# A change to a kernel

A Trainium2 kernel in raw Bass. Each change is traced through the code before it is run; then its result is given, and at the end why.

## The inputs

From the reference program:

~~~python
D_MODEL = 1024
BATCH = 1
SEQ = 1024
DEPTH = 2
GLA_HEADS = 4
GLA_DK = 64
GLA_DV = 128
GLA_GATE_RANK = 16
GLA_TAU = 16.0
GLA_CHUNK = 64
MLA_HEADS = 4
MLA_NOPE = 128
MLA_ROPE = 64
MLA_V = 128
MLA_Q_RANK = 256
MLA_KV_RANK = 128
ROPE_THETA = 10000.0
ATTN_BLOCK = 128
D_GLA = GLA_HEADS * GLA_DV
D_MLA = MLA_HEADS * MLA_V
D_MIX = D_GLA + D_MLA
D_FF = 4 * D_MODEL
N_MOD = 6
RMS_EPS = 1e-6
IN_SIZES = (GLA_HEADS * GLA_DK, GLA_HEADS * GLA_DK, D_GLA, D_GLA, GLA_GATE_RANK,
            MLA_Q_RANK, MLA_KV_RANK, MLA_ROPE)
D_IN = sum(IN_SIZES)
DEPTH_2 = 1
HEAD_DIM = 64
D_ATTN = D_MODEL // 2
N_HEADS = D_ATTN // HEAD_DIM
DILATED_GROUPS = ((128, 1), (512, 4), (2048, 16))
N_GROUPS = len(DILATED_GROUPS)
N_QKV = 3 * N_GROUPS * N_HEADS * HEAD_DIM
D_HYENA = D_MODEL // 2
HYENA_ORDER = 2
FILTER_EMB = 33
FILTER_WIDTH = 64
DECAY_TARGET = 1e-2
FAST_DECAY_PCT = 0.3
SLOW_DECAY_PCT = 1.5
N_IN = N_QKV + D_ATTN + 3 * D_HYENA + D_HYENA + 2 * D_MODEL
LN_EPS = 1e-5
def setup_inputs(seed=0):
    out = dict(first_inputs(seed))
    for name, value in second_inputs(seed + 1).items():
        if name != "x":
            out[name + "_2"] = value
    return out
def setup_inputs(seed=0):
    import zlib
    import numpy as np
    out = dict(_drawn_inputs(seed))
    spreads = {}
    factors = {'gla_out_norm': 7.305,
     'q_a_norm': 8.0,
     'kv_a_norm': 8.0,
     'q_norm_nope': 8.0,
     'k_norm_nope': 8.0,
     'q_norm_rope': 8.0,
     'k_norm_rope': 8.0,
     'b_ada_2': 54.908,
     'b_in_2': 64.0,
     'conv_b_2': 64.0,
     'filt_freq_2': 13.216,
     'filt_bias_2': 25.211,
     'w_proj_attn_2': 10.452,
     'b_out_2': 64.0,
     'ln_b_2': 5.907,
     'filt_b2_2': 2.941,
     'filt_b3_2': 4.241}
    for name, (base, spread) in spreads.items():
        noise = np.random.default_rng([zlib.crc32(name.encode()), seed]).standard_normal(out[name].shape)
        drawn = base * np.exp(spread * noise) if base else spread * noise
        out[name] = __import__('jax').numpy.asarray(drawn.astype(out[name].dtype))
    for name, factor in factors.items():
        out[name] = (out[name] * factor).astype(out[name].dtype)
    return out
~~~

## The kernel

This version passes the check below. Parts that the changes do not touch are left out, as marked.

~~~python
import math
from contextlib import ExitStack
from dataclasses import dataclass
import numpy as np
import concourse.bass as bass
from concourse import mybir
from concourse.alu_op_type import AluOpType as ALU
F = mybir.dt.float32
R = mybir.dt.float32r
I32 = mybir.dt.int32
U8 = mybir.dt.uint8
ACT = mybir.ActivationFunctionType
AX = mybir.AxisListType
P = 128
HP = 64
S = 1024
HS = 512
# ... lines 18 to 28 left out
HALF = (slice(0, HS), slice(HS, S))
# ... lines 30 to 33 left out
    at = 0
# ... lines 35 to 59 left out
NVEC = vec_layout()
class Signal:
    every = []
    def __init__(self, sem):
        self.sem, self.n, self.at = sem, 0, {}
        Signal.every.append(self)
    def next(self, *event, by=1):
        self.n += by
        self.at[event] = self.n
        return self.sem, by
# ... lines 70 to 83 left out
def in_order(*parts):
    live = [[next(p), i, p] for i, p in enumerate(parts)]
    while live:
        first = min(live, key=lambda x: x[:2])
        first[0] = next(first[2], None)
        if first[0] is None:
            live.remove(first)
TILE = 11.3
FILTERS = 23.0
# ... lines 93 to 101 left out
def first_tile(at, step=2.4):
    return lambda k: at + step * k
def second_tile(at, step=2.4):
# ... lines 105 to 209 left out
def weight_places():
# ... lines 211 to 213 left out
    place, before, last = [], [], [None, None]
    n = 0
    for j, (key, _) in enumerate(WEIGHTS):
        if key in spare:
            place.append(spare[key])
            before.append(None)
        else:
            place.append(n % 2)
            before.append(last[n % 2])
# ... lines 223 to 225 left out
PLACE, BEFORE = weight_places()
class Memory:
    def __init__(self, nc, top):
        def sb(ctx, name, shape, dt=F):
            return ctx.enter_context(nc.sbuf_tensor(name, shape, dt))
        self.PS = top.enter_context(nc.psum_tensor("PS", [P, 8, HS], F))
        self.X = sb(top, "X", [P, 8, S])
# ... lines 233 to 242 stand in the diff
        self.mod = sb(top, "mod", [P, 120])
        self.mod1 = sb(top, "mod1", [P, 16])
        self.rstat = sb(top, "rstat", [P, 24])
        self.col = sb(top, "col", [P, 3])
        with ExitStack() as c:
            self.hst = sb(c, "hst", [P, S], R)
            self.wph = sb(c, "wph", [P, 2, 2, HS], R)
            self.wpl = sb(c, "wpl", [P, 2, 2, HS], R)
            with ExitStack() as c2:
                self.feat = sb(c2, "feat", [33, S])
                self.h12 = sb(c2, "h12", [P, HS])
# ... lines 254 to 272 left out
        with ExitStack() as mix:
            with ExitStack() as c:
                self.QK = sb(c, "QK", [P, 4, S])
                self.VT = sb(c, "VT", [P, 8, HS])
            self.wol = [sb(mix, "wol0", [P, 4, S], R), sb(mix, "wol1", [P, 4, S], R)]
# ... lines 278 to 281 left out
            with ExitStack() as c:
                hi, lo = sb(c, "hi1", [P, 8, S], R), sb(c, "lo1", [P, 8, S], R)
                self.norm1 = (hi, lo, self.QK, flat[:, 0:S])
                self.rang, self.rk = flat[:, S:S + HS], flat[:, S + HS:2 * S]
                self.rr = self.VT[:, 4:8, :]
                self.vf = sb(c, "vf", [P, 2, S])
                self.qd = sb(c, "qd", [P, S])
                self.kdT = sb(c, "kdT", [P, 7, P])
# ... lines 290 to 295 stand in the diff
                self.wkv = self.VT[:, 6:8, :].rearrange("p a b -> p (a b)")
                self.qp = sb(c, "qp", [P, 2, S])
                self.kp = sb(c, "kp", [P, S])
                self.rope = sb(c, "rope", [P, 2, S])
                self.pb = sb(c, "pb", [P, S + HS])
# ... lines 301 to 305 left out
                self.woh = sb(c, "woh", [P, 4, S], R)
                self.qx = [qx0, sb(c, "qx1", [P, S])]
            with ExitStack() as c:
                sb(c, "gap2", [P, 42, P * 2])
                self.wxh = sb(c, "wxh", [P, 3, S], R)
                self.wxl = sb(c, "wxl", [P, 3, S], R)
# ... lines 312 to 363 left out
def build(nc, D, out):
    Signal.every.clear()
    top = ExitStack()
    with top:
# ... lines 368 to 370 left out
        PS, X, raw, WH, WL, QK, VT = m.PS, m.X, m.raw, m.WH, m.WL, m.QK, m.VT
        ident, ones, vecs, mod, mod1 = m.ident, m.ones, m.vecs, m.mod, m.mod1
# ... lines 373 to 383 left out
        CONST, VECS = signal("const_loaded"), signal("vecs_loaded")
# ... lines 385 to 406 left out
        ML_PE, ML_ACT, ML_DVE = signal("mla_pe"), signal("mla_act"), signal("mla_dve")
# ... lines 408 to 419 left out
        CB_IN = [signal("spectrum_loaded_0"), signal("spectrum_loaded_1")]
        R_IN = [signal("gates_loaded_0"), signal("gates_loaded_1")]
        MG_PE, MG_ACT, MG_DVE = signal("merge_pe"), signal("merge_act"), signal("merge_dve")
        XB_IN, XB2_IN = signal("x_back"), [signal("x_back_2_0"), signal("x_back_2_1")]
        FO_ACT, FO_DVE = signal("wout2_act"), signal("wout2_dve")
        FN_ACT, FN_DVE, OUT = signal("final_act"), signal("final_dve"), signal("out_stored")
        SPARE = m.const[:, :, :].rearrange("p a b -> p (a b)")
        def spare_pe(pe, b, n, x=SPARE):
            for _ in range(n):
                pe.matmul(bank[b], x[:, 0:P], x, start=True, stop=True)
        def spare_norm_pe(pe):
            yield FIRST_BLOCKS - 0.8
            spare_pe(pe, 4, 2)
        def source(key):
            if key[0] == "wout":
                _, l, part, two = key
                return D["wout"][l, 2 * two:2 * two + 2, :, HS * part:HS * part + HS].rearrange("m p k -> p m k")
# ... lines 437 to 445 left out
        def table_low(j):
            key = WEIGHTS[j][0]
            src = D["dft"][1, key[1] * 4 + key[2]] if key[0] == "dft" else D["idft"][1, key[1]]
# ... lines 449 to 451 left out
        PLACES = [(WH[:, i, :], WL[:, i, :]) for i in range(2)] + [(m.wxh[:, i, :], m.wxl[:, i, :]) for i in range(3)]
# ... lines 453 to 469 left out
        def weights_sp(sp):
            for j, (key, _) in enumerate(WEIGHTS):
# ... lines 472 to 476 left out
                sp.dma_start(halves(to) if key[0] == "wout" else to, source(key)).then_inc(*W_RAW[j % 2].next(j, by=16))
                if is_table(j):
                    to, src = table_low(j)
# ... lines 480 to 482 left out
                    sp.dma_start(to[:, :], src).then_inc(*W_RAW[j % 2].next(j, by=16))
        def weights_act(act):
            for j in range(len(WEIGHTS)):
# ... lines 486 to 488 left out
                act.activation(PLACES[PLACE[j]][0], raw[:, j % 2, :], ACT.Copy).then_inc(*W_HI.next(j))
                if is_table(j):
                    act.activation(PLACES[PLACE[j]][1], table_low(j)[0][:, :], ACT.Copy).then_inc(*W_TABLE.next(j))
        def weights_dve(dve):
            for j in range(len(WEIGHTS)):
# ... lines 494 to 497 left out
                high, low = PLACES[PLACE[j]]
                dve.tensor_tensor(low, raw[:, j % 2, :], high.bitcast(F), ALU.subtract).then_inc(*W_LO.next(j))
        def weight_tile(j, k=8):
            return tuple(w.rearrange("p (k m) -> p k m", k=k) for w in PLACES[PLACE[j]])
        def ada_pool(pool):
            for k, (w, j, at) in enumerate(ADA):
# ... lines 504 to 510 left out
                if k == 104:
                    pool.wait_ge(*ADA_DOT[103])
                    pool.dma_start(m.cond[:, :], D["c_2"].partition_broadcast(P)).then_inc(*COND2_IN.next(0, by=16))
# ... lines 514 to 517 left out
                src = D["w_ada"][w, j] if w < 2 else D["w_ada_2"][j] if w == 2 else D["down_rows" if w == 3 else "out_rows"][j]
                pool.dma_start(m.adab[:, k % 2, :], src).then_inc(*ADA_IN[k % 2].next(k, by=16))
# ... lines 520 to 554 left out
        def gate_row_dve(dve, x):
            gate, ready, place, _, _, _ = gate_row(x)
            for hf in range(2):
# ... lines 558 to 561 left out
                for n in range(4):
                    dve.tensor_scalar(place[:, n * P:(n + 1) * P], ident, gate[:, 4 * hf + n:4 * hf + n + 1], None, ALU.mult).then_inc(
                        *GR_DVE.next("diagonal", x, hf))
        def gate_row_pe(pe, x):
            _, _, place, banks, _, _ = gate_row(x)
            for hf in range(2):
                yield gate_row_at(x) + 1.6 + 3.5 * hf
                pe.wait_ge(*GR_DVE["diagonal", x, hf])
                pe.matmul(bank[banks[hf]], ones[:, :], place, start=True, stop=True).then_inc(*GR_PE.next("row", x, hf))
        def gate_row_act(act, x):
            _, _, _, banks, to, free = gate_row(x)
            for hf in range(2):
# ... lines 574 to 576 left out
                act.activation(to[:, HALF[hf]], bank[banks[hf]], ACT.Copy).then_inc(*GR_ACT.next("row", x, hf))
        def setup_sp(sp):
            yield 0.0
            sp.dma_start(m.feat[:, :], D["feat"]).then_inc(*FE_FIRST.next(0, by=16))
            sp.dma_start(m.fw1[:, :], D["fw1"]).then_inc(*FE_FIRST.next(0, by=16))
            sp.dma_start(vecs[:, :], D["vecs"]).then_inc(*VECS.next(0, by=16))
            sp.dma_start(m.cond[:, :], D["c"].partition_broadcast(P)).then_inc(*COND_IN.next(0, by=16))
# ... lines 584 to 590 stand in the diff
            sp.dma_start(m.lmask[:, :, :], D["lmask"]).then_inc(*LM_IN.next(0, by=16))
            for nt in range(8):
                sp.dma_start(m.dec[:, nt, :], D["decay"][nt]).then_inc(*DEC_IN.next(0, by=16))
            for i in range(8):
                sp.dma_start(X[:, i, :], D["xT"][i * P:(i + 1) * P, :]).then_inc(*X_IN.next(0, by=16))
        def setup_pool(pool):
            yield 0.0
            pool.memset(m.ft[:, 0, :], 1.0).then_inc(*FE_POOL.next("ones"))
# ... lines 599 to 604 left out
        def feature_angle(dve, event, x, k, r):
            dve.wait_ge(*FE_DVE.now())
            for n, c in enumerate((C1, C2)):
# ... lines 608 to 611 left out
        def setup_dve(dve):
# ... lines 613 to 630 left out
            dve.wait_ge(*CONST[0])
            feature_low(dve, 1)
        def feature_low(dve, hf):
            rows = slice(64, P)
            dve.wait_ge(*FE_ACT["high", hf])
            dve.tensor_tensor(m.hst[rows, HALF[hf]], m.h3[rows, HALF[hf]], m.hst[rows, HALF[hf]].bitcast(F),
                              ALU.subtract).then_inc(*FE_DVE.next("low", hf))
# ... lines 638 to 641 left out
        def setup_weights_dve(dve):
            for cs in range(2):
# ... lines 644 to 646 left out
                for o in range(2):
                    dve.tensor_tensor(m.wpm[:, cs, o, :], m.w4[:, o, 0, :], m.w4[:, o, 1, :],
                                      ALU.subtract if cs else ALU.add).then_inc(*WPM.next("sum", cs, o))
            for cs in range(2):
                yield (21.5, 38.9)[cs]
                for o in range(2):
                    dve.wait_ge(*FE_ACT["weights", cs, o])
                    dve.tensor_tensor(m.wpl[:, cs, o, :], m.wpm[:, cs, o, :], m.wph[:, cs, o, :].bitcast(F),
                                      ALU.subtract).then_inc(*WPM.next("low", cs, o))
# ... lines 656 to 667 left out
        def setup_act(act):
# ... lines 669 to 673 left out
            for i in range(2):
                yield 12.0 + 7 * i
                act.wait_ge(*FE_DVE["angle", i])
                act.activation(m.h12[:, :], m.fred[:, 1, 0:HS], ACT.Sin, bias=0.0).then_inc(*FE_ACT.next(i))
            for hf in range(2):
# ... lines 679 to 682 left out
                act.activation(m.hst[:, HALF[hf]], m.h3[:, HALF[hf]], ACT.Copy).then_inc(*FE_ACT.next("high", hf))
        def setup_weights_act(act):
            for cs in range(2):
                yield (14.0, 22.5)[cs]
                for o in range(2):
                    act.wait_ge(*WPM["sum", cs, o])
                    act.activation(m.wph[:, cs, o, :], m.wpm[:, cs, o, :], ACT.Copy).then_inc(*FE_ACT.next("weights", cs, o))
        def setup_pe(pe):
            yield 0.0
            early = m.ft[:, 0, :]
            rows = [slice(0, 64), slice(64, P)]
            pe.wait_ge(*FE_POOL["ones"])
            spare_pe(pe, 7, 1, early)
            pe.wait_ge(*FE_FIRST[0])
            for hf in range(2):
                mm = pe.matmul(PS[rows[hf], 0, :], m.fw1[:, :], m.feat[:, HALF[hf]], start=True, stop=True)
            mm.then_inc(*FE_PE.next(0))
            spare_pe(pe, 7, 4, early)
            yield 13.0
            pe.wait_ge(*FE_IN[0])
            pe.wait_ge(*FE_ACT[0])
            for hf in range(2):
                mm = pe.matmul(PS[rows[hf], 1, :], m.fw2[rows[hf], :], m.h12[rows[hf], :], start=True, stop=True)
            mm.then_inc(*FE_PE.next(1))
            spare_pe(pe, 7, 4, early)
            yield 20.5
            pe.wait_ge(*FE_ACT[1])
            for hf in range(2):
                pe.matmul(bank[2 + hf], m.fw3[rows[hf], :], m.h12[rows[hf], :], start=True, stop=True).then_inc(
                    *FE_PE.next(2, hf))
            spare_pe(pe, 7, 4, early)
# ... lines 714 to 716 left out
        def filters_pe(pe):
            for cs, nt, at in FILTER_TICKS:
                yield FILTERS + 12 + at
                par, n4 = nt // 4, nt % 4
                if cs == 0 and nt == 0:
                    pe.wait_ge(*CONST[0])
                    pe.wait_ge(*W4_IN[0])
                    pe.wait_ge(*FE_ACT[2, 0])
                    for o in range(2):
                        pe.matmul(PS[0:1, o, :], m.h3[R64, 0:1], m.w4[R64, o, 0, :], start=True,
                                  stop=True).then_inc(*FI_PE.next("middle", o))
                if cs == 0 and nt in (0, 2):
                    pe.wait_ge(*FE_DVE["low", nt // 2])
                for o in range(2):
                    if nt == 0:
                        pe.wait_ge(*WPM["low", cs, o])
                    if nt > 1 or cs:
                        pe.wait_ge(*FI_DVE["value", (cs, nt - 2, o) if nt > 1 else (0, 6 + nt, o)])
                    tokens = slice(par + 256 * n4, par + 256 * n4 + 255, 2)
                    pe.matmul(filter_bank(nt, o), m.hst[:, tokens], m.wph[:, cs, o, :], start=True, stop=False)
                    pe.matmul(filter_bank(nt, o), m.hst[:, tokens], m.wpl[:, cs, o, :], start=False, stop=True).then_inc(
                        *FI_PE.next(cs, nt, o))
        def filters_dve(dve):
            for cs, nt, at in FILTER_TICKS:
# ... lines 741 to 743 left out
                for o in range(2):
                    s = (2 * nt + o) % 4
                    dve.wait_ge(*FI_PE[cs, nt, o])
                    if 16 * cs + 2 * nt + o > 3:
                        was = (cs, nt - 2, o) if nt > 1 else (0, nt + 6, o)
                        dve.wait_ge(*FI_ACT["high", was])
# ... lines 750 to 782 left out
        def filter_spectra_pe(pe):
            for cs in range(2):
                for mt in range(4):
                    j = TILE_OF["dft", cs, mt][0]
                    wh, wl = weight_tile(j)
                    for nt in range(8):
                        yield filter_tick(cs, mt, nt)
                        par = nt // 4
                        if mt == 0:
                            pe.wait_ge(*FI_DVE["low", (cs, nt, 0)])
                            pe.wait_ge(*FI_POOL["low", (cs, nt, 1)])
                        if nt == 0:
                            pe.wait_ge(*W_TABLE[j])
                        if nt % 4 == 0 and (cs or mt):
                            was = (cs, mt - 1) if mt else (0, 3)
                            pe.wait_ge(*(FI_DVE["sum", was, 1] if par else FI_ACT["even", was, 1]))
                        for w, r in ((wh, m.hh), (wh, m.hl), (wl, m.hh)):
                            for o in range(2):
                                mm = pe.matmul(bank[2 * o + par], w[:, nt, :], r[:, nt, o, :],
                                               start=nt % 4 == 0 and w is wh and r is m.hh,
                                               stop=nt % 4 == 3 and w is wl)
                        if cs == 0 and mt == 3 or nt in (3, 7):
                            mm.then_inc(*W_MM.next(j, nt))
                            W_MM.at[j,] = W_MM.n
# ... lines 807 to 873 left out
        FIRST_SUMS = FILTERS + 93.5
        FIRST_ROOTS = FILTERS + 94.5
        FIRST_BLOCKS = filter_tick(1, 3, 7) + 4.8
        def first_norm_pe(pe):
# ... lines 878 to 882 left out
        def first_norm_act(act):
# ... lines 884 to 954 left out
        def half_norm_pe(pe, l, part):
# ... lines 956 to 1004 left out
        def half_norm_act(act, l, part):
# ... lines 1006 to 1040 left out
        def gemm_by_halves_pe(pe, j, at, hi, lo, b, free, step=1.4):
# ... lines 1042 to 1053 left out
        def gemm_pe(pe, j, at, hi, lo, b, first, free, step=1.4):
# ... lines 1055 to 1091 left out
        def win_first_pe(pe, l):
# ... lines 1093 to 1101 left out
        def win_pe(pe, l):
# ... lines 1103 to 1119 left out
        def win_act(act, l):
# ... lines 1121 to 1186 left out
        def rope_act(act):
            for hf in range(2):
                for x in range(2):
                    yield rope_at(hf) + 6 + 0.5 * x
                    act.wait_ge(*RO_DVE["angle", hf, 1])
                    act.activation(m.rr[:, 2 * hf + x, :], m.rr[:, 2 * hf + x, :], ACT.Sin, bias=0.0).then_inc(
                        *RO_ACT.next(hf, x))
# ... lines 1194 to 1196 left out
        def mixer_table(act, l):
# ... lines 1198 to 1376 left out
        def gla_levels_pe(pe, l):
            for pr in range(2):
                q, k = QK[:, 2 * pr, :], QK[:, 2 * pr + 1, :]
                before = None
                for lv in [7] + list(range(7)):
                    lhs, rhs = (k, q) if lv == 7 else (LEVEL[:, lv % 2, :],) * 2
                    for g4 in range(2):
# ... lines 1384 to 1393 left out
                        for x in range(4):
                            c = slice((4 * g4 + x) * P, (4 * g4 + x + 1) * P)
                            for hd in range(2):
                                rows = slice(64 * hd, 64 * hd + 64)
# ... lines 1398 to 1422 left out
        def gla_outputs_pe(pe, l):
            for pr in range(2):
# ... lines 1425 to 1445 left out
                for u in range(4):
# ... lines 1447 to 1449 left out
                    pe.matmul(bank[2 if u % 2 else 7], ones[:, :], X[:, u % 2, HALF[0]], start=True, stop=True).then_inc(
                        *GL_PE.next("norm", l, 4 * pr + u))
        def gla_exponents_dve(dve, l):
            for pr in range(2):
                for u in range(4):
                    hd, hf = divmod(u, 2)
                    a1, a2 = X[:, u % 2, HALF[0]], X[:, u % 2, HALF[1]]
                    yield unit_norm_at(l, pr) + ((5.8, 6.5, 14.8, 17.4) if pr else (5.8, 8.4, 14.8, 19.2))[u]
                    dve.wait_ge(*GL_ACT["spread", l, 4 * pr + u])
                    dve.scalar_tensor_tensor(out=a1, in0=m.vf[:, hd, HALF[hf]], scalar=0.0, in1=a1, op0=ALU.min,
                                             op1=ALU.subtract).then_inc(*DVE_OWN.next())
                    dve.wait_ge(*DVE_OWN.now())
                    dve.scalar_tensor_tensor(out=a2, in0=a2, scalar=-0.5, in1=a1, op0=ALU.mult, op1=ALU.add).then_inc(
# ... lines 1463 to 1479 left out
        def gla_outputs_act(act, l):
            for pr in range(2):
                for hd in range(2):
                    for g4 in range(2):
                        yield out_at(l, pr) + 4.4 * (2 * hd + g4) + 3.7
                        act.wait_ge(*GL_PE["out", l, pr, hd, g4])
                        act.activation(QK[:, 2 * pr + hd, HALF[g4]], bank[2 if g4 else 7], ACT.Copy).then_inc(
                            *GL_ACT.next("out", l, pr, hd, g4))
        def gla_squares_act(act, l):
            for pr in range(2):
                for u in range(4):
                    hd, hf = divmod(u, 2)
                    a1 = X[:, u % 2, HALF[0]]
# ... lines 1493 to 1498 left out
                    act.activation(a1, QK[:, 2 * pr + hd, HALF[hf]], ACT.Square, bias=0.0).then_inc(
                        *GL_ACT.next("square", l, 4 * pr + u))
        def gla_spread_act(act, l):
            for pr in range(2):
                for u in range(4):
                    hd, hf = divmod(u, 2)
                    a1, a2 = X[:, u % 2, HALF[0]], X[:, u % 2, HALF[1]]
# ... lines 1506 to 1508 left out
                    act.activation(a1, m.vf[:, hd, HALF[hf]], ACT.Abs, bias=0.0).then_inc(*ACT_OWN.next())
                    act.wait_ge(*ACT_OWN.now())
                    act.activation(a1, a1, ACT.Exp, bias=0.0, scale=-1.0).then_inc(*ACT_OWN.next())
# ... lines 1512 to 1515 left out
                    act.activation(a1, a1, ACT.Ln, bias=1.0).then_inc(*GL_ACT.next("spread", l, 4 * pr + u))
# ... lines 1517 to 1544 left out
        def mla_units(l):
# ... lines 1546 to 1581 left out
            for hf in range(2):
                tq.append(put(2 * hf, "norm", hf, src=mq, dst=mq, gain=[vc(f"q_a{l}", i) for i in range(2)], mat=ones, n=256,
                              rows=P, after=None))
# ... lines 1585 to 1605 left out
        def unit_done(l, u):
            sig = ML_ACT if u.kind in ("project", "values") else ML_DVE
            return sig["done", l, u.lane, u.i]
        def bank_left(l, u):
            if u.kind == "newton":
                return ML_DVE["read", l, u.lane, u.i]
            return ML_ACT["rstd", l, u.lane, u.i] if u.kind == "norm" else unit_done(l, u)
        def scratch_left(l, units, i):
            had = [u for u in units[:i] if u.kind in ("norm", "newton", "rotate")]
            return had[-1] if had else None
# ... lines 1616 to 1621 stand in the diff
            sp.dma_start(m.wkv[:, :], D["w_kv_up"][l]).then_inc(*ML_WKV.next(l, by=16))
            yield mixer_at(l) - 0.5
            sp.wait_ge(*W_MM[TILE_OF["win", l, 3][0]])
            sp.dma_start(m.wq[:, :, :], D["w_q_up"][l]).then_inc(*ML_W.next(l, by=16))
            if l == 0:
                sp.wait_ge(*RO_OUT[1])
            for x in range(2):
                sp.dma_start(m.rope[:, x, :], D["sp_rope"][x]).then_inc(*ML_ROPE.next(l, by=16))
        def mla_pe(pe, l, lane):
            units = mla_units(l)[0][lane]
            b = 3 + lane
            for u in units:
                yield u.at + (1 if u.kind in ("norm", "newton") else 0)
                if u.kind in ("copy", "exchange"):
                    continue
                if u.i:
                    pe.wait_ge(*bank_left(l, units[u.i - 1 - (units[u.i - 1].kind in ("copy", "exchange"))]))
# ... lines 1639 to 1644 stand in the diff
                                       stop=x == len(u.src) - 1)
                elif u.kind == "project":
                    pe.wait_ge(*unit_done(l, u.after))
                    pe.wait_ge(*(ML_WKV if len(u.w) == 1 else ML_W)[l])
                    for x, (w, r) in enumerate(zip(u.w, u.rhs)):
                        mm = pe.matmul(bank[b], w, r[:, HALF[u.hf]], start=x == 0, stop=x == len(u.w) - 1)
                elif u.kind == "rotate":
                    pe.wait_ge(*unit_done(l, u.after))
                    mm = pe.matmul(PS[0:u.rows, b, :], m.rotm[0:u.rows, 0:u.rows], u.src[0:u.rows, HALF[u.hf]],
                                   start=True, stop=True)
                else:
                    pe.wait_ge(*unit_done(l, u.after))
                    for x in range(4):
                        ch = 4 * u.hf + x
                        mm = pe.matmul(PS[:, b, x * P:(x + 1) * P], m.mkv[:, ch * P:(ch + 1) * P],
                                       m.wkv[:, HS + u.head * P:HS + (u.head + 1) * P], start=True, stop=True)
                mm.then_inc(*ML_PE.next(l, lane, u.i))
# ... lines 1662 to 1664 left out
        def mla_act(act, l, lane):
# ... lines 1666 to 1668 left out
            for u in units:
                yield u.at + (0 if u.kind in ("norm", "newton") else 0.6 if u.kind == "values" and (u.head, u.hf) == (1, 0) else 1.8)
                if u.kind in ("norm", "newton"):
                    if u.after is not None:
                        act.wait_ge(*unit_done(l, u.after))
                    elif u.rows == 64:
# ... lines 1675 to 1681 left out
                    was = scratch_left(l, units, u.i)
                    if was:
                        act.wait_ge(*unit_done(l, was))
                    elif lane == 3:
# ... lines 1686 to 1691 stand in the diff
                    act.wait_ge(*ML_PE[l, lane, u.i])
                    act.activation(a1, PS[0:u.rows, b, :], ACT.Ln, bias=m.col[0:u.rows, 0:1], scale=1.0 / u.n).then_inc(
                        *ACT_OWN.next())
                    act.wait_ge(*ACT_OWN.now())
                    act.activation(a1, a1, ACT.Exp, bias=0.0, scale=-0.5).then_inc(*ML_ACT.next("rstd", l, lane, u.i))
                    if u.kind == "newton":
                        act.wait_ge(*ML_ACT.now())
                        act.activation(a2, a1, ACT.Square, bias=0.0).then_inc(*ML_ACT.next("again", l, lane, u.i))
                elif u.kind == "project":
                    act.wait_ge(*ML_PE[l, lane, u.i])
                    head_left(act, l, u.head)
                    act.activation(u.dst[:, HALF[u.hf]], bank[b], ACT.Copy).then_inc(*ML_ACT.next("done", l, lane, u.i))
                elif u.kind == "values":
                    act.wait_ge(*ML_PE[l, lane, u.i])
                    head_left(act, l, u.head)
                    act.activation(m.vt[:, u.head % 2, 4 * u.hf:4 * u.hf + 4, :], by_block(bank[b], 4), ACT.Copy).then_inc(
                        *ML_ACT.next("done", l, lane, u.i))
        def mla_dve(dve, l, lane):
            units = mla_units(l)[0][lane]
            b = 3 + lane
            s1, s2 = SCRATCH[lane]
# ... lines 1713 to 1718 stand in the diff
                        dve.scalar_tensor_tensor(out=a2, in0=PS[0:u.rows, b, :], scalar=EPS * u.n, in1=a2, op0=ALU.add,
                                                 op1=ALU.mult).then_inc(*ML_DVE.next("read", l, lane, u.i))
                        dve.wait_ge(*ML_DVE.now())
                        dve.tensor_scalar(a2, a2, -0.5 / u.n, 1.5, ALU.mult, ALU.add).then_inc(*DVE_OWN.next())
                        dve.wait_ge(*DVE_OWN.now())
                        dve.tensor_tensor(a1, a1, a2, ALU.mult).then_inc(*DVE_OWN.next())
                        dve.wait_ge(*DVE_OWN.now())
                    else:
                        dve.wait_ge(*ML_ACT["rstd", l, lane, u.i])
                    for d, x, g in zip(u.dst, u.src, u.gain):
                        step = dve.scalar_tensor_tensor(out=d[0:u.rows, HALF[u.hf]], in0=x[0:u.rows, HALF[u.hf]], scalar=g,
                                                        in1=a1, op0=ALU.mult, op1=ALU.mult)
                    step.then_inc(*ML_DVE.next("done", l, lane, u.i))
                elif u.kind == "rotate":
                    yield u.at + 1
                    x, to = u.src[0:u.rows, HALF[u.hf]], u.dst[0:u.rows, HALF[u.hf]]
                    dve.wait_ge(*ML_PE[l, lane, u.i])
                    dve.wait_ge(*ML_ROPE[l])
                    dve.tensor_tensor(a2, PS[0:u.rows, b, :], m.rope[0:u.rows, 0, HALF[u.hf]], ALU.mult)
                    dve.tensor_tensor(to, x, m.rope[0:u.rows, 1, HALF[u.hf]], ALU.mult).then_inc(*DVE_OWN.next())
                    dve.wait_ge(*DVE_OWN.now())
                    dve.tensor_tensor(to, to, a2, ALU.add).then_inc(*ML_DVE.next("done", l, lane, u.i))
                elif u.kind == "exchange":
# ... lines 1742 to 1744 left out
                    dve.tensor_copy(u.dst[0:64, HALF[u.hf]], u.src[64:128, HALF[u.hf]]).then_inc(
# ... lines 1746 to 1820 left out
        def attend_dve(dve, l, h, qb):
# ... lines 1822 to 1826 left out
            dve.tensor_tensor(s[:, qb * P:w], s[:, qb * P:w], m.negm[:, :], ALU.add).then_inc(*DVE_OWN.next())
# ... lines 1828 to 1838 left out
            if large:
# ... lines 1840 to 1843 left out
                dve.tensor_copy(m.pT[:, 4:qb + 1, :], by_block(PS[:, 1, 0:(qb - 3) * P], qb - 3)).then_inc(
                    *AT_DVE.next("turned", l, h, qb))
        def attend_act(act, l, h, qb):
# ... lines 1847 to 1860 left out
            act.activation(m.pT[:, x0:x0 + n, :], by_block(PS[:, 0 if large else 2, 0:n * P], n), ACT.Copy).then_inc(
# ... lines 1862 to 1864 left out
            act.activation(OM[:, h, qb * P:(qb + 1) * P], PS[:, 7 if large else 1, 0:P], ACT.Copy).then_inc(
# ... lines 1866 to 1869 left out
        def wout_sp(sp, l):
# ... lines 1871 to 1873 left out
            for i in (4, 5, 6, 7):
                sp.dma_start(X[:, i, :], D["sp_x"][i]).then_inc(*XB_IN.next(l, by=16))
            yield unit_norm_at(l, 1)
            sp.wait_ge(*GL_PE["out", l, 1, 1, 1])
            for i in (2, 3):
                sp.dma_start(X[:, i, :], D["sp_x"][i]).then_inc(*XB_IN.next(l, by=16))
            yield unit_norm_at(l, 1) + 21
            sp.wait_ge(*GL_DVE["normed", l, 7])
            for i in (0, 1):
                sp.dma_start(X[:, i, :], D["sp_x"][i]).then_inc(*XB_IN.next(l, by=16))
# ... lines 1884 to 1966 left out
        def wout_sums_dve(dve, l):
            for part in range(2):
                for x in range(16):
# ... lines 1970 to 1977 left out
                    rows = X[:, n, HALF[hf]]
# ... lines 1979 to 2154 left out
        QB = [m.qb0[:, :], X2[:, 0, :]]
# ... lines 2156 to 2158 left out
        MB = [X[:, 3 + g, :] for g in range(3)]
        LB, DN = X[:, 6, :], X[:, 7, :]
# ... lines 2161 to 2177 left out
        def project_act(act):
            for p, tile in enumerate(PROJECTED):
# ... lines 2180 to 2183 left out
                for hf in range(2):
                    yield project_end(p, hf) + 0.1 + 0.2 * hf
                    act.wait_ge(*half_done(TILE_OF["win2", tile][0], hf))
                    if tile < 56:
# ... lines 2188 to 2193 left out
                        dst = (QB[u % 2], m.kb[u % 2][:, 64:64 + S], m.vb[:, 64:64 + S])[n]
# ... lines 2195 to 2293 left out
        def dilated_spread_pe(pe):
            for u in range(12):
                for q in range(-1, 3 if u % 3 == 2 else 0):
# ... lines 2297 to 2303 left out
                    src = LB if q >= 0 else MB[u % 3]
# ... lines 2305 to 2447 left out
        def dilated_spread_act(act):
            for u in range(12):
                g = u % 3
                for q in range(-1, 3 if g == 2 else 0):
# ... lines 2452 to 2459 left out
                    dst = LB if q >= 0 else MB[g]
# ... lines 2461 to 2496 left out
        def rest_dve(dve):
            for n in range(20):
# ... lines 2499 to 2506 left out
                if 4 <= n < 16:
                    j = n - 4
                    pad = m.pad[:, n % 2, :]
                    dst = X[:, j, :] if j < 8 else X2[:, j - 8, :]
# ... lines 2511 to 2521 left out
                dst = Yb[:, n, :] if n < 4 else X2[:, n - 16, :]
# ... lines 2523 to 2844 left out
        def wout2_sp(sp):
            for i in range(8):
# ... lines 2847 to 2851 left out
                sp.dma_start(X[:, i, :], D["sp_x"][i]).then_inc(*XB2_IN[i // 4].next(0, by=16))
# ... lines 2853 to 2887 left out
        def wout2_dve(dve):
# ... lines 2889 to 2894 left out
            for n in range(8):
# ... lines 2896 to 2899 left out
                dve.tensor_tensor(X[:, n, :], X[:, n, :], MEAN, ALU.subtract).then_inc(*FO_DVE.next("shifted", n))
# ... lines 2901 to 2921 left out
        def last_norm_pe(pe):
            for hf in range(2):
# ... lines 2924 to 2927 left out
                pe.matmul(bank[hf], ones[:, :], MERGED_SUM[:, HALF[hf]], start=True, stop=True).then_inc(
# ... lines 2929 to 2935 left out
        def last_norm_act(act):
            for hf in range(2):
                yield wout2_at(1) + 1.0 + 0.1 * hf
                act.wait_ge(*LS_PE["mean", hf])
                act.activation(MEAN[:, HALF[hf]], bank[hf], ACT.Copy, scale=1.0 / S).then_inc(*LS_ACT.next("mean", hf))
            for n in range(7):
# ... lines 2942 to 2948 left out
                act.activation(SQUARE if n else SQUARES, X[:, n, :], ACT.Square, bias=0.0).then_inc(*LS_ACT.next("square", n))
            yield ends_at(0) - 4
            act.preload_act_table_set(EXPLN)
            for hf in range(2):
# ... lines 2953 to 2955 left out
                act.activation(LAST[:, HALF[hf]], X[:, 7, HALF[hf]], ACT.Square, bias=0.0).then_inc(*LS_ACT.next("square", 7, hf))
# ... lines 2957 to 2962 left out
                act.activation(m.ftmp[:, 0, HALF[hf]], y, ACT.Square, bias=0.0).then_inc(*LS_ACT.next("again", hf))
        def last_norm_dve(dve):
            for n in range(1, 7):
                yield wout2_end(n, 1) + 3.2
                dve.wait_ge(*LS_ACT["square", n])
# ... lines 2968 to 2982 left out
        def final_dve(dve):
            for hf in range(2):
                for i in range(8):
# ... lines 2986 to 2988 left out
                    dve.wait_ge(*LS_ACT[("square", i, hf) if i == 7 else ("square", i)])
# ... lines 2990 to 2997 left out
        def final_sp(sp):
            for hf in range(2):
                for i in range(8):
                    yield final_at(hf, i) + 1.8
                    sp.wait_ge(*FN_ACT[i, hf])
                    sp.dma_start(out[i * P:(i + 1) * P, HALF[hf]], X[:, i, HALF[hf]]).then_inc(*OUT.next(0, by=16))
            sp.wait_ge(*OUT[0])
        def per_layer(part, engine):
            return [part(engine, l) for l in range(DEPTH)]
        def sp_program(sp):
            in_order(weights_sp(sp), setup_sp(sp), filter_spectra_sp(sp), rope_sp(sp), *per_layer(win_sp, sp),
                     *per_layer(gla_sp, sp), *per_layer(mla_sp, sp), *per_layer(wout_sp, sp),
                     second_sp(sp), project_sp(sp), merge_sp(sp), wout2_sp(sp), final_sp(sp))
        def blocks(part, engine):
            return [part(engine, l, h, qb) for l in range(DEPTH) for h in range(4) for qb in range(8)]
        def lanes(part, engine):
            return [part(engine, l, lane) for l in range(DEPTH) for lane in range(4)]
# ... lines 3015 to 3021 stand in the diff
                     project_first_pe(pe), project_pe(pe), dilated_values_pe(pe), dilated_pe(pe), dilated_spread_pe(pe), rest_pe(pe), turned_pe(pe), spectrum_pe(pe), inverse_pe(pe),
                     merge_pe(pe), wout2_pe(pe), last_norm_pe(pe))
        def dve_program(dve):
            in_order(weights_dve(dve), ada_dve(dve), setup_dve(dve), setup_weights_dve(dve), setup_cond_dve(dve), filters_dve(dve), filter_spectra_dve(dve),
                     first_squares_dve(dve), *norms(first_norm_dve, half_norm_dve, dve), *per_layer(win_dve, dve), rope_dve(dve),
                     *per_layer(gla_decays_dve, dve), *per_layer(gla_levels_dve, dve), *per_layer(gla_states_dve, dve), *per_layer(gla_exponents_dve, dve),
                     *per_layer(gla_normed_dve, dve), *lanes(mla_dve, dve),
                     *blocks(attend_dve, dve), *per_layer(wout_dve, dve), *per_layer(wout_sums_dve, dve), *per_layer(mlp_dve, dve), *per_layer(last_group_dve, dve), shift_dve(dve), *[gate_row_dve(dve, x) for x in range(2)],
                     dilated_dve(dve), dilated_sums_dve(dve), rest_dve(dve), turned_dve(dve), spectrum_dve(dve), product_dve(dve),
# ... lines 3031 to 3037 stand in the diff
                     project_act(act), dilated_values_act(act), dilated_act(act), dilated_spread_act(act), rest_act(act), turned_act(act),
                     spectrum_act(act), inverse_act(act), merge_act(act), merged_act(act), wout2_act(act), last_norm_act(act), final_act(act))
        def pool_program(pool):
            in_order(ada_pool(pool), setup_pool(pool), filters_pool(pool), *per_layer(gla_pool, pool), product_pool(pool))
# ... lines 3042 to 3054 left out
def two_parts(table):
    part, power = np.frexp(table)
    high = np.ldexp(np.round(part * 2048) / 2048, power)
# ... lines 3058 to 3154 left out
        win.append(tiles(np.concatenate([m, kv, q, gq, gk, gv, go], axis=1)))
# ... lines 3156 to 3175 left out
def kernel(**inputs):
# ... lines 3177 to 3180 left out
    arrays, D = {}, {}
    for name, a in arrange(x).items():
        a = np.ascontiguousarray(a)
        arrays[f"in_{name}"] = a
        D[name] = nc.dram_tensor(f"in_{name}", a.shape, mybir.dt.from_np(a.dtype), kind="ExternalInput").ap()
    for name, shape in SCRATCH.items():
        D[name] = nc.dram_tensor(name, shape, F, kind="Internal").ap()
# ... lines 3188 to 3191 left out
~~~

## The check

Each version is built for the chip and then run in the instruction-level simulator with its race detector on. The run must end, and the outputs must be finite and agree with the reference within bounds. A version can fail by a data race, a semaphore race, a deadlock, NaN or inf, wrong values, a read of memory that it has not written, or a refusal by the build. The simulator fills memory that was never written with NaN and refuses most reads of bytes that still belong to an earlier tile.

## Change 1, to the kernel above

~~~diff
--- before.py
+++ after.py
@@ -233,10 +233,15 @@
         self.raw = sb(top, "raw", [P, 2, S])
         self.WH = sb(top, "WH", [P, 2, S], R)
         self.WL = sb(top, "WL", [P, 2, S], R)
+        with ExitStack() as c:
+            self.adab_r = sb(c, "adab_r", [P, 2, S], R)
+            sb(c, "gap3", [P, NVEC])
+            self.const_r = sb(c, "const_r", [P, 4, P], R)
         self.adab = sb(top, "adab", [P, 2, S])
         self.vecs = sb(top, "vecs", [P, NVEC])
         self.const = sb(top, "const", [P, 4, P])
-        self.ident, self.ones, self.onesbd, self.rotm = (self.const[:, i, :] for i in range(4))
+        self.ident, self.rotm = self.const[:, 0, :], self.const[:, 3, :]
+        self.ones, self.onesbd = (self.const_r[:, i, :].bitcast(F) for i in (1, 2))
         self.negm = sb(top, "negm", [P, P])
         self.lmask = sb(top, "lmask", [P, 8, P], U8)
         self.cond = sb(top, "cond", [P, S])
@@ -290,6 +295,11 @@
                 self.st = sb(c, "st", [P, 7, P])
                 self.wg = sb(c, "wg", [P, 256])
                 self.el = sb(c, "el", [P, 8])
+            with ExitStack() as c:
+                sb(c, "gap5", [P, 9, S])
+                sb(c, "gap6", [P, HS])
+                self.pb_r = sb(c, "pb_r", [P, S + HS], R)
+                self.pT_r = sb(c, "pT_r", [P, 12, P], R)
             with ExitStack() as c:
                 self.wq = sb(c, "wq", [P, 2, 768])
                 qx0 = sb(c, "qx0", [P, S])
@@ -584,7 +594,7 @@
             sp.dma_start(m.fw2[:, :], D["fw2"]).then_inc(*FE_IN.next(0, by=16))
             sp.dma_start(m.fw3[:, :], D["fw3"]).then_inc(*FE_IN.next(0, by=16))
             sp.dma_start(m.w4[:, :, :, :].rearrange("p a b c -> p (a b c)"), D["fw4"]).then_inc(*W4_IN.next(0, by=16))
-            for dst, name in ((ident, "ident"), (ones, "ones"), (m.onesbd, "onesbd"), (m.rotm, "rotm"), (m.negm, "negm")):
+            for dst, name in ((ident, "ident"), (m.const[:, 1, :], "ones"), (m.const[:, 2, :], "onesbd"), (m.rotm, "rotm"), (m.negm, "negm")):
                 sp.dma_start(dst[:, :], D[name]).then_inc(*CONST.next(0, by=16))
             sp.dma_start(m.fso[0:1, 0, :, :], D["fbias"]).then_inc(*FBIAS_IN.next(0, by=16))
             yield 2.0
@@ -1616,6 +1626,15 @@
         SCRATCH = [(m.t1[:, HALF[0]], m.t2[:, HALF[0]]), (m.t1[:, HALF[1]], m.t2[:, HALF[1]]),
                    (m.pb[:, 0:HS], m.pb[:, HS:S])]
         SCRATCH.append(tuple(m.pT[:, 4 * x:4 * x + 4, :].rearrange("p a b -> p (a b)") for x in range(2)))
+        SPLIT = [(m.adab_r[:, 0, HALF[x]], m.adab_r[:, 1, HALF[x]]) for x in range(2)] + [(m.pb_r[:, 0:HS], m.pb_r[:, HS:S])]
+        SPLIT.append(tuple(m.pT_r[:, 4 * x:4 * x + 4, :].rearrange("p a b -> p (a b)") for x in range(2)))
+        def ones_act(act):
+            yield 50.0
+            act.wait_ge(*CONST[0])
+            act.activation(m.const_r[:, 1:3, :], m.const[:, 1:3, :], ACT.Copy).then_inc(*ML_ACT.next("ones"))
+        def ones_pe(pe):
+            yield FIRST_SUMS - 0.1
+            pe.wait_ge(*ML_ACT["ones"])
         def mla_sp(sp, l):
             yield out_at(l, 1) + 18
             sp.wait_ge(*GL_PE["out", l, 1, 1, 1])
@@ -1639,6 +1658,13 @@
                 else:
                     pe.wait_ge(*GL_DVE["picked", l, 1, 6, 1])
                 if u.kind in ("norm", "newton"):
+                    if len(u.src) == 1:
+                        pe.wait_ge(*ML_DVE["rest", l, lane, u.i])
+                        mat = m.const_r[0:u.rows, 2 if u.mat is m.onesbd else 1, 0:u.rows]
+                        for x, a in enumerate(SPLIT[lane]):
+                            mm = pe.matmul(PS[0:u.rows, b, :], mat, a[0:u.rows, :], start=x == 0, stop=x == 1)
+                        mm.then_inc(*ML_PE.next(l, lane, u.i))
+                        continue
                     pe.wait_ge(*ML_ACT["square", l, lane, u.i])
                     for x, a in enumerate(SCRATCH[lane][:len(u.src)]):
                         mm = pe.matmul(PS[0:u.rows, b, :], u.mat[0:u.rows, 0:u.rows], a[0:u.rows, :], start=x == 0,
@@ -1686,6 +1712,8 @@
                         act.wait_ge(*W_MM[TILE_OF["win", l, 3][0]])
                     for x, a in zip(u.src, (s1, s2)):
                         sq = act.activation(a[0:u.rows, :], x[0:u.rows, HALF[u.hf]], ACT.Square, bias=0.0)
+                    if len(u.src) == 1:
+                        sq = act.activation(SPLIT[lane][1][0:u.rows, :], u.src[0][0:u.rows, HALF[u.hf]], ACT.Square, bias=0.0)
                     sq.then_inc(*ML_ACT.next("square", l, lane, u.i))
                     yield u.at + 2
                     a1, a2 = s1[0:u.rows, :], s2[0:u.rows, :]
@@ -1713,6 +1741,12 @@
             for u in units:
                 a1, a2 = s1[0:u.rows, :], s2[0:u.rows, :]
                 if u.kind in ("norm", "newton"):
+                    if len(u.src) == 1:
+                        yield u.at + 0.9
+                        dve.wait_ge(*ML_ACT["square", l, lane, u.i])
+                        high, low = SPLIT[lane][1][0:u.rows, :], SPLIT[lane][0][0:u.rows, :]
+                        dve.tensor_tensor(low, a1, high.bitcast(F), ALU.subtract).then_inc(
+                            *ML_DVE.next("rest", l, lane, u.i))
                     yield u.at + (4 if u.kind == "norm" else 5.4 if u.late else 4.5)
                     if u.kind == "newton":
                         dve.wait_ge(*ML_ACT["again", l, lane, u.i])
@@ -3015,7 +3049,7 @@
         def norms(first, by_halves, engine):
             return [first(engine)] + [by_halves(engine, l, x) for l, x in ((0, 1), (1, 0), (1, 1), (2, 0))]
         def pe_program(pe):
-            in_order(setup_pe(pe), filters_pe(pe), filter_spectra_pe(pe), *norms(first_norm_pe, half_norm_pe, pe), spare_norm_pe(pe), *per_layer(win_first_pe, pe), *per_layer(win_pe, pe),
+            in_order(setup_pe(pe), filters_pe(pe), filter_spectra_pe(pe), ones_pe(pe), *norms(first_norm_pe, half_norm_pe, pe), spare_norm_pe(pe), *per_layer(win_first_pe, pe), *per_layer(win_pe, pe),
                      *per_layer(win_values_pe, pe), *per_layer(gla_decays_pe, pe), *per_layer(gla_levels_pe, pe),
                      *per_layer(gla_outputs_pe, pe), *lanes(mla_pe, pe),
                      *blocks(attend_pe, pe), *per_layer(wout_pe, pe), *per_layer(mlp_first_pe, pe), *per_layer(mlp_pe, pe), *per_layer(last_group_pe, pe), shift_pe(pe), *[gate_row_pe(pe, x) for x in range(2)],
@@ -3031,7 +3065,7 @@
                      spread_inverse_dve(dve), inverse_dve(dve), merge_dve(dve), merged_dve(dve), wout2_dve(dve), merged_sum_dve(dve), last_norm_dve(dve), final_dve(dve))
         def act_program(act):
             in_order(weights_act(act), setup_act(act), setup_weights_act(act), filters_act(act), filter_spectra_act(act), first_squares_act(act),
-                     *norms(first_norm_act, half_norm_act, act), *per_layer(win_act, act), rope_act(act), *per_layer(mixer_table, act),
+                     ones_act(act), *norms(first_norm_act, half_norm_act, act), *per_layer(win_act, act), rope_act(act), *per_layer(mixer_table, act),
                      *per_layer(gla_decays_act, act), *per_layer(gla_outputs_act, act), *per_layer(gla_squares_act, act),
                      *per_layer(gla_spread_act, act), *per_layer(gla_gates_act, act), *lanes(mla_act, act),
                      *blocks(attend_act, act), *per_layer(wout_act, act), *per_layer(mlp_act, act), *per_layer(last_group_act, act), shift_act(act), *[gate_row_act(act, x) for x in range(2)],
~~~

### Trace

1. The hunks, in order.
- Memory, top: a closed scope allocates `adab_r` [P,2,S] R, `gap3`, `const_r` [P,4,P] R, followed by `adab`, `vecs`, `const`. `ones` and `onesbd` become F views of `const_r`.
- Memory, mixer: a closed scope allocates `gap5` [P,9,S], `gap6` [P,HS], `pb_r` [P,S+HS] R, `pT_r` [P,12,P] R.
- `setup_sp`: the ones and onesbd DMAs target `m.const[:, 1]` and `m.const[:, 2]`; `CONST` keeps five DMAs.
- `SPLIT`, `ones_act` (event `ML_ACT "ones"`), `ones_pe` are new.
- `mla_pe`: single-source norms wait on `ML_DVE "rest"` and run two R matmuls into bank `3 + lane`.
- `mla_act`: a second Square into `SPLIT[lane][1]`, which carries "square".
- `mla_dve`: a subtract into `SPLIT[lane][0]`, event "rest".
- `pe_program`, `act_program`: the two new parts join.

2. Aliases at top. `adab_r` takes 8192 bytes, `gap3` 4·NVEC, `const_r` 2048. The scope closes and the same three sizes follow in the same order, so `adab_r` lies on `adab` and `const_r` on `const`. Peak space does not grow.

3. Aliases in the mixer. `pb_r` starts at 9·4096 + 2048 = 38912 bytes. Before `pb` the printed tensors are `wq` 6144, `qx0` 4096, `qp` 8192, `kp` 4096, `rope` 8192, together 30720. The difference is 8192 bytes, and every printed line from `wq` to `pb` is contiguous, with `wkv` only a view of `VT`. So `pb` covers 30720 to 36864 and `pb_r` covers 38912 to 45056: it does not lie on `pb` by the printed lines. `pT_r` covers 45056 to 51200. What lies from 36864 onward begins in lines 301 to 305, which are left out. This holds unless the scope holds further tensors; the diff context shows `wq`, `qx0` and then line 296 `wkv`, and the hunk of lines 290 to 295 ends at `qx0`, so no hidden line sits there.

4. A check on step 3 against the hunk header. `@@ -290,6` spans `st`, `wg`, `el`, `with`, `wq`, `qx0`: six lines, and 296 follows. The count stands as far as numbering goes, so the offset of 30720 is what the lines show. `SCRATCH` uses `m.t1`, `m.t2` for lanes 0 and 1 while `SPLIT` uses `adab_r`; whether `t1`, `t2` are views of `adab` is in lines left out. The shapes fit that: `t1` halves against `adab_r[:, 0]` halves, `t2` against `adab_r[:, 1]`. For lane 2 the same pattern needs `pb_r` on `pb`, and it is 8192 bytes further, on bytes of some other live mixer tensor such as `pT`, `vt` or `negm`-free scratch from lines 301 to 305.

5. Do lanes 2 and 3 need the alias? `high = SPLIT[lane][1]`, `low = SPLIT[lane][0]`. ACT writes `s1` (F square) and `high` (R square); DVE reads `a1` and `high`, writes `low`; PE reads both under the `_r` names. Every read of a `SPLIT` operand follows a write under that name, so no unwritten read arises there. The data flow is complete without the alias. The risk is the other owner of those bytes: `pb_r[:, 0:S]` is 38912 to 43008 and `pT_r[:, 0:8]` is 45056 to 49152. If `m.pT` follows `pb` with 12·512 = 6144 bytes it covers 36864 to 43008, and lane 3's `SCRATCH` (36864 to 40960) would overlap lane 2's `low` (38912 to 40960). Lanes 2 and 3 have no printed wait on each other. The placement is in unseen lines, so this stays a suspicion.

6. If the alias does hold for a lane, is the in-place order sound? ACT: Square into `s1`, Square into `s2` bytes, increment "square". DVE: `wait_ge(ML_ACT["square"])`, then `low = a1 - high`, written over `a1` element for element. The increment sits on the second Square only; the Trainium skill, PSUM — Partial Sum Buffer, gives the ScalarE queue as strict FIFO. PE waits "rest". ACT's `Ln` into `a1` waits `ML_PE[l, lane, u.i]`, after both matmuls. The next Square waits `unit_done(l, was)`. These close.

7. Names across the alias. After PE, ACT writes `a1` under the F name and the next unit's DVE reads `a1` after a fresh F write. In the aliased case DVE's `a2` for newton is written by ACT's "again" Square first. Each name is rewritten before it is read.

8. `ones_act`. It waits `CONST[0]`, the full 80, then copies `const[:, 1:3]` onto the same bytes under `const_r`. Who else reads these bytes? `SPARE = m.const[:, :, :]` flattened, all four planes. `spare_norm_pe` runs `spare_pe(pe, 4, 2)` with `x=SPARE` at `FIRST_BLOCKS - 0.8`. `ones_pe` yields at 23 + 93.5 − 0.1 = 116.4; `FIRST_BLOCKS` follows the last filter tick, and its value comes from lines left out. If it is later than 116.4, the wait on "ones" orders the read, so no race. But the read is under the name `const`, of planes 1 and 2 whose last write was under `const_r`. The simulator refuses most reads of bytes that belong to another tile. The kernel's own `QK`/`VT` scope shows closed-scope tensors in use, yet each such use is written under its name first. `SPARE` is never rewritten after 50.0, so `pe.matmul(bank[b], x[:, 0:P], x, ...)` reads 1024 bytes per partition last written as `const_r`.

9. Does that read come before the mixer? `spare_norm_pe` sits in the first norm, before `win_pe` and the MLA lanes. It precedes any fault of step 5. Earlier `spare_pe` calls in `setup_pe` pass `early`, which is `ft`. Other calls between 50 and 116 in omitted lines cannot be traced.

10. Build rules. The Trainium skill, DMA: Bandwidth & Descriptors, says a float32r destination always casts and needs GpSimd; the DMA now targets F `const`, which is legal on SP. R matmul operands `mat` and `SPLIT` are written by ACT or DVE as R. `ones` as an F bitcast feeds F matmuls. With `u.rows` 64 the output is partitions 0 to 63, one bank, `start` on the first matmul.

11. Order of tracing. `ML_ACT["ones"]` and `ML_DVE["rest"]` are cross-engine lookups like the existing ones; "ones" at 50.0 is the first `ML_ACT` increment and shifts all counts by 1 consistently. The cycle ACT square (u.at), DVE rest (u.at + 0.9), PE (u.at + 1), ACT `Ln` (u.at + 2) ascends in time, so no deadlock appears.

12. Weighing. The `SPARE` read of bytes rewritten under `const_r` occurs on every schedule and comes first; it fails if the simulator tracks ownership by tensor name across such aliases. The offset mismatch of `pb_r` suggests a later race or wrong values but rests on unseen placement. The forecast is a refused read at `spare_norm_pe`, with a data race in lanes 2 and 3 second and a pass third.

Verdict before the run: it reads memory that it has not written, or goes out of bounds (chance of passing: 30 in 100).

### Result

The version read memory that it had not written, or went out of bounds.

~~~text
RuntimeError: Attempt to read data for sbuf tensor const (id: 15) accessed memory that's potentially conflicting with
  - const_r (line 230, 
~~~

## Trying a fix

Step 8 found it: `SPARE` flattens all four planes of `m.const`, while `ones_act` writes planes 1 and 2 as `const_r`. The message names exactly this pair and is cut after "line 230". Spare matmuls need a source outside planes 1 and 2; plane 0, `ident`, keeps its name.

~~~diff
--- before.py
+++ after.py
@@ -434,8 +434,10 @@
         FO_ACT, FO_DVE = signal("wout2_act"), signal("wout2_dve")
         FN_ACT, FN_DVE, OUT = signal("final_act"), signal("final_dve"), signal("out_stored")
-        SPARE = m.const[:, :, :].rearrange("p a b -> p (a b)")
+        SPARE = m.const[:, 0, :]
         def spare_pe(pe, b, n, x=SPARE):
+            width = x.shape[-1]
             for _ in range(n):
-                pe.matmul(bank[b], x[:, 0:P], x, start=True, stop=True)
+                for c in range(0, HS, width):
+                    pe.matmul(PS[:, b, c:c + width], x[:, 0:P], x, start=True, stop=True)
         def spare_norm_pe(pe):
             yield FIRST_BLOCKS - 0.8
~~~

The spare matmuls of `spare_norm_pe` now read only plane 0, which `ones_act` leaves alone, and four outputs of 128 columns still fill the bank. A left-out direct use of `SPARE` at its old width would break the build. The larger risk is the placement of `pb_r` and `pT_r`: by the printed sizes `pb_r` starts 8192 bytes past `pb`, so a second overlap may show once the first fault is gone. Chance of passing: 50 in 100.

The patched version passed the check.

The run confirms that a wide `SPARE` read was behind the refusal; the patched version was not run on a chip. By the code the patch only quiets the check: no printed line uses the filler results. It gives up the single 512-column filler matmul for four of 128. "need a source outside planes 1 and 2" is too strong: `ones` and `onesbd` are read there through `const_r`. The feared overlap raised nothing.

## Why change 1 failed

The rule comes from the check and the message: most reads under one name of bytes held by another tensor are refused, and this matmul read is one of them. `SPARE = m.const[:, :, :]` also stands in the passing kernel, where those bytes had no second name. By the printed code only the checker objects: the bytes hold the copied constants.

The trace in hindsight. Step 8 decided it, and steps 2 and 8 hold. The message does not name the reading instruction; the run of the patched version ties it to the `SPARE` span. That version still reads `ident` through `const` after the copy and passes, so ownership goes by bytes, not by the whole tensor.

Steps 8 and 9 rested on left-out lines for `filter_tick`, from which the printed `FIRST_BLOCKS` is computed, and for other `spare_pe` calls. Steps 4 and 5 guessed the places of `t1`, `t2` and `pT`. The second fault suspected there, the 8192-byte offset of `pb_r`, stands unchanged in the patched version and raised no race or wrong value in the simulator; on the chip it is not run.

To carry over. When a change lays an alias over an existing SBUF tensor and writes part of it under the new name, list every view of the old name that covers those bytes, whole-tensor views for filler matmuls included. Check that none is read under the old name after that write, unless the bytes are first written again under the old name.
